# A change to a kernel

A Trainium2 kernel in Tile. Each change is traced through the code before it is run; then its result is given, and at the end why.

## The inputs

From the reference program:

~~~python
D_MODEL = 1024
BATCH = 1
SEQ = 512
DEPTH = 2
GRID_W = 64
CTX_LEN = 256
EPS = 1e-6
NEG_INF = -1e30
D_A = 512
CONV_A = 31
H_B = 8
DH_B = 64
D_B = H_B * DH_B
NA_ROWS = 8
NA_COLS = 16
H_C = 4
DK_C = 128
DV_C = 128
D_CQK = H_C * DK_C
D_CV = H_C * DV_C
SHORT_CONV = 4
SC_PAD_L = SHORT_CONV // 2
SC_PAD_R = SHORT_CONV - 1 - SC_PAD_L
CHUNK = 64
ROPE_BASE = 10000.0
N_BRANCH = 3
D_FF = 2816
FFN_CONV = 3
N_IN = 2 * D_A + 3 * D_B + 2 * D_CQK + 2 * D_CV + 4 * H_C + N_BRANCH * D_MODEL
kernel_name = "hybrid_conv_na_gdn_flow_block"
_drawn_inputs = setup_inputs
def setup_inputs(seed: int = 0) -> dict:
    key = jax.random.key(seed)
    ks = jax.random.split(key, 32)
    f32 = jnp.float32
    def nrm(k, shape, scale):
        return jax.random.normal(k, shape, f32) * scale
    def gain(k, shape):
        return 1.0 + 0.02 * jax.random.normal(k, shape, f32)
    a_init = jax.random.uniform(ks[17], (DEPTH, 2, H_C), f32, 1.0, 16.0)
    dt = jnp.exp(jax.random.uniform(ks[18], (DEPTH, 2, H_C), f32, math.log(1e-3), math.log(1e-1)))
    return {
        "x": nrm(ks[0], (BATCH, SEQ, D_MODEL), 1.0),
        "c": nrm(ks[1], (BATCH, D_MODEL), 1.0),
        "ctx": nrm(ks[2], (BATCH, CTX_LEN, D_MODEL), 1.0),
        "c_ctx": nrm(ks[3], (D_MODEL,), 1.0),
        "ada_w": nrm(ks[4], (DEPTH, D_MODEL, 6 * D_MODEL), 0.5 * D_MODEL ** -0.5),
        "ada_b": nrm(ks[5], (DEPTH, 6 * D_MODEL), 0.01),
        "norm1_g": gain(ks[6], (DEPTH, D_MODEL)),
        "norm2_g": gain(ks[7], (DEPTH, D_MODEL)),
        "w_in": nrm(ks[8], (DEPTH, D_MODEL, N_IN), D_MODEL ** -0.5),
        "conv_a_w": nrm(ks[9], (DEPTH, CONV_A, D_A), CONV_A ** -0.5),
        "conv_a_b": nrm(ks[10], (DEPTH, D_A), 0.01),
        "ln_a_g": gain(ks[11], (DEPTH, D_A)),
        "ln_a_b": nrm(ks[12], (DEPTH, D_A), 0.01),
        "qn_g": gain(ks[13], (DEPTH, DH_B)),
        "kn_g": gain(ks[14], (DEPTH, DH_B)),
        "rpb": nrm(ks[15], (DEPTH, H_B, 2 * NA_ROWS - 1, 2 * NA_COLS - 1), 0.1),
        "conv_c_w": nrm(ks[16], (DEPTH, SHORT_CONV, 2 * D_CQK + D_CV), SHORT_CONV ** -0.5),
        "a_log": jnp.log(a_init),
        "dt_bias": dt + jnp.log(-jnp.expm1(-dt)),
        "onorm_g": gain(ks[19], (DEPTH, DV_C)),
        "w_branch": nrm(ks[20], (DEPTH, N_BRANCH, D_A, D_MODEL), D_A ** -0.5),
        "w_out": nrm(ks[21], (DEPTH, D_MODEL, D_MODEL), D_MODEL ** -0.5),
        "ffn_up": nrm(ks[22], (DEPTH, D_MODEL, 2 * D_FF), D_MODEL ** -0.5),
        "ffn_conv_w": nrm(ks[23], (DEPTH, FFN_CONV, 2 * D_FF), FFN_CONV ** -0.5),
        "ffn_conv_b": nrm(ks[24], (DEPTH, 2 * D_FF), 0.01),
        "ffn_down": nrm(ks[25], (DEPTH, D_FF, D_MODEL), D_FF ** -0.5),
    }
def setup_inputs(seed=0):
    import zlib
    import numpy as np
    out = dict(_drawn_inputs(seed))
    spreads = {}
    factors = {'ctx': 2.889,
     'ada_b': 3.936,
     'norm1_g': 8.0,
     'norm2_g': 6.403,
     'conv_a_b': 64.0,
     'ln_a_g': 64.0,
     'ln_a_b': 200.0,
     'qn_g': 8.0,
     'kn_g': 8.0,
     'rpb': 30.149,
     'onorm_g': 8.0,
     'ffn_conv_b': 23.761}
    for name, (base, spread) in spreads.items():
        noise = np.random.default_rng([zlib.crc32(name.encode()), seed]).standard_normal(out[name].shape)
        drawn = base * np.exp(spread * noise) if base else spread * noise
        out[name] = jnp.asarray(drawn.astype(out[name].dtype))
    for name, factor in factors.items():
        out[name] = (out[name] * factor).astype(out[name].dtype)
    return out
~~~

## The kernel

This version passes the check below. Parts that the changes do not touch are left out, as marked.

~~~python
from collections import deque
from contextlib import ExitStack
import numpy as np
import concourse.bass as bass
import concourse.tile as tile
from concourse import mybir
F32 = mybir.dt.float32
F32R = mybir.dt.float32r
I32 = mybir.dt.int32
AF = mybir.ActivationFunctionType
ALU = mybir.AluOpType
AX = mybir.AxisListType
PSUM = bass.MemoryType.PSUM
DRAM = bass.MemoryType.DRAM
NL, NX, NT = 512, 256, 768
DEPTH = 2
EPS = 1e-6
NEG = -1e30
GW = 64
NFF = 22
FF_PARTS = ((0, 5), (5, 10), (10, 14), (14, 18), (18, 22))
WCOL = 1088
TAP_SPLIT = ((25, 25, 50), (40, 40, 80))
FILL = dict(e=3.5, sub=38.0, y32=1.0, t32=2.5, y64=1.0, t64=1.0, a=0.4, b=0.6, c=0.4, d=0.6, out=1.5, pre=2.5, att=2.5)
K_ID, K_TF, K_TB, K_MF, K_MB = (128 * i for i in range(5))
K_S1024, K_S32, K_SEL = 640, 672, 704
K_N = 706
_PAR = [("n1", 8), ("n2", 8), ("cab", 4), ("lag", 4), ("lab", 4), ("qn", 1), ("kn", 1), ("alog", 8), ("dtb", 8),
        ("ong", 128), ("caw", 124), ("ccw", 48), ("ffw", 132), ("ffb", 44), ("adab", 48)]
P_OFF, P_N = {}, 0
# ... lines 31 to 33 left out
def _rsqrt(nc, sm, x, n, name):
    V = nc.vector
    w = 128 if n > 24 else 24
    bf = 1 if w == 128 else 2
    t = sm.tile([128, w], F32, tag=f"rs{w}t", name=name + "t", bufs=bf)[:, :n]
    y = sm.tile([128, w], F32, tag=f"rs{w}{name}", name=name + "y", bufs=bf)[:, :n]
    V.tensor_scalar(t.bitcast(I32), x.bitcast(I32), 1, None, ALU.arith_shift_right)
    V.tensor_scalar(y.bitcast(I32), t.bitcast(I32), -1, 0x5F3759DF, ALU.mult, ALU.add)
    for _ in range(3):
# ... lines 43 to 46 left out
class Net:
    def __init__(self, tc, A, out, dbg=None):
        self.tc, self.nc, self.A, self.out, self.dbg = tc, tc.nc, A, out, dbg
        self.queue, self.live, self.primed = deque(), None, None
    def dump(self, name, ap):
        if self.dbg is not None and name in self.dbg:
            self.nc.sync.dma_start(self.dbg[name], ap)
    def run(self):
        tc, nc, A = self.tc, self.nc, self.A
        with ExitStack() as es:
            pool = lambda n, b, **k: es.enter_context(tc.tile_pool(name=n, bufs=b, **k))
# ... lines 58 to 66 left out
            kc = self.cst.tile([128, K_N], F32, name="kc")
# ... lines 68 to 70 left out
            self.nrm = self.cst.tile([128, 96], F32, name="nrm")
            self.par = self.cst.tile([128, DEPTH, P_N], F32, name="par")
            self.xsrc = {"l": A["xT"], "c": A["cxT"]}
            self.open_zx()
            self.x = {"l": [], "c": []}
            parts = (("l", 0, NL), ("c", 0, NX))
            def load_x(s, n):
                for k in range(8):
                    t = self.zx.tile([128, n], F32, tag=f"z{s}{k}", name=f"x{s}{k}")
                    nc.sync.dma_start(t, self.xsrc[s][k])
                    self.x[s].append(t)
            with tc.tile_pool(name="start", bufs=1) as sp:
# ... lines 83 to 106 left out
    def open_zx(self):
        self.zes = ExitStack()
        self.zx = self.zes.enter_context(self.tc.tile_pool(name="zx", bufs=1, side="right"))
    def p(self, l, name):
        a, b = P_OFF[name]
        return self.par[:, l, a:b]
    def bank(self, name="b"):
        return self.pb.tile([128, 512], F32, tag="b", name=name)
    def acc(self, name="m"):
        return self.pm.tile([128, 512], F32, tag="m", name=name)
    def raw(self, src, n):
        r = self.wp.tile([128, WCOL], F32, tag="raw", name="raw", bufs=2)
        self.nc.sync.dma_start(r[:, :n], src)
        return r
    def wunit(self, src, n):
        r = self.raw(src, n)
        hi = self.wp.tile([128, WCOL], F32R, tag="whi", name="whi")
        lo = self.wp.tile([128, WCOL], F32R, tag="wlo", name="wlo")
        self.nc.scalar.copy(hi[:, :n], r[:, :n])
        self.nc.vector.tensor_sub(lo[:, :n], r[:, :n], hi[:, :n])
        return hi, lo
    def mm_b(self, outs, w, xs):
        n = len(xs[0])
        for k in range(n):
            wk = w(k)
            for i, (a, b) in enumerate(((0, 0), (0, 1), (1, 0))):
                for o, x in zip(outs, xs):
                    self.nc.tensor.matmul(o, wk[a], x[k][b], start=(k == 0 and i == 0), stop=(k == n - 1 and i == 2))
    def mm_a(self, o, x, w):
        n = len(x)
        for k in range(n):
            wk = w(k)
            for i, (a, b) in enumerate(((0, 0), (0, 1), (1, 0))):
                self.nc.tensor.matmul(o, x[k][a], wk[b], start=(k == 0 and i == 0), stop=(k == n - 1 and i == 2))
    def pair_tiles(self, s, k):
        n = NL if s == "l" else NX
        hi = self.act.tile([128, n], F32R, tag=f"h{s}{k}", name=f"h{s}{k}")
        lo = self.act.tile([128, n], F32R, tag=f"o{s}{k}", name=f"o{s}{k}")
        return hi, lo
    def ada_setup(self):
        nc = self.nc
        c = self.sm.tile([128, 16], F32, name="c")
        th = self.sm.tile([128, 16], F32, name="th0")
        nc.sync.dma_start(c, self.A["c2"])
        nc.scalar.activation(th, c, AF.Tanh, scale=0.5)
        nc.vector.scalar_tensor_tensor(th, th, 1.0, c, ALU.add, ALU.mult)
        self.csl = self.cst.tile([128, 8, 32], F32, name="csl")
        nc.vector.memset(self.csl, 0.0)
        nc.vector.tensor_scalar(self.csl[:, :, 0:2], th.rearrange("p (k r) -> p k r", r=2), 0.5, None, ALU.mult)
        self.mc = [self.cst.tile([128, 48, 2], F32, name=f"mc{l}") for l in range(DEPTH)]
    def ada_steps(self, l, chunks, pool=None):
        nc = self.nc
        halves = [(n, h) for n in chunks for h in range(2)]
        ring, st = [], {}
        def load(i):
            if i < len(halves):
                n, h = halves[i]
                r = (pool or self.wp).tile([128, 4, 512], F32, tag="ar", name="ar", bufs=8 if pool else 1)
                nc.sync.dma_start(r, self.A["ada_w"][l, 512 * h:512 * h + 512, 512 * n:512 * n + 512]
                                  .rearrange("(k p) c -> p k c", p=128))
                ring.append(r)
        def step(i):
            n, h = halves[i]
            if i == 0:
                for j in range(2 if pool else 1):
                    load(j)
            if h == 0:
                st["ps"] = self.bank("ada")
            ps, r = st["ps"], ring[i]
            for k in range(4):
                nc.tensor.matmul(ps[32 * k:32 * k + 32, :], self.csl[:, 4 * h + k, :], r[:, k, :], start=h == 0, stop=h == 1)
            load(i + (2 if pool else 1))
            if h == 0:
                return
            ev = self.tp.tile([128, 512], F32, tag="t0", name="adae")
            nc.scalar.copy(ev, ps)
            for j in range(4):
                nc.tensor.transpose(ps[:, 128 * j:128 * j + 128], ev[:, 128 * j:128 * j + 128], self.ident)
            m = self.mc[l][:, 4 * n:4 * n + 4, :]
            nc.vector.tensor_reduce(m, ps.rearrange("p (a k r) -> p a r k", a=4, k=4)[:, :, 0:2, :], AX.X, ALU.add)
            nc.vector.tensor_tensor(m, m, self.p(l, "adab")[:, 4 * n:4 * n + 4].unsqueeze(2).to_broadcast([128, 4, 2]),
                                    ALU.add)
        return [lambda i=i: step(i) for i in range(len(halves))]
    def ada_gain(self, l, which, gname, k0=0, k1=8):
        g = self.sm.tile([128, 8, 2], F32, tag="gain", name="gain")
        self.nc.vector.scalar_tensor_tensor(
            g[:, k0:k1, :], self.mc[l][:, 8 * which + k0:8 * which + k1, :], 1.0,
            self.p(l, gname)[:, k0:k1].unsqueeze(2).to_broadcast([128, k1 - k0, 2]), ALU.add, ALU.mult)
        return g
    def new_h(self, streams=(("l", NL), ("c", NX))):
        return {s: [self.pair_tiles(s, k) for k in range(8)] for s, _ in streams}
    def norm_stat(self, x, part):
        nc, kc = self.nc, self.kc
        s, a, e = part
        n = e - a
        q = n // 4
        ps = self.bank("nps")
        for k in range(8):
            sq = self.tp.tile([128, 512], F32, tag="t1", name="sq")
            nc.scalar.activation(sq[:, :n], x[s][k][:, a:e], AF.Square)
            g = 32 * (k % 4)
            nc.tensor.matmul(ps[g:g + 32, :n], kc[:, K_S1024:K_S1024 + 32], sq[:, :n], start=k < 4, stop=k >= 4)
        pe = self.tp.tile([128, 512], F32, tag="t0", name="npe")
        nc.scalar.copy(pe[:, :n], ps[:, :n])
        p2 = self.bank("nps2")
        for g in range(4):
            nc.tensor.matmul(p2[32 * g:32 * g + 32, :q], kc[:, K_S32:K_S32 + 32], pe[:, q * g:q * g + q],
                             start=True, stop=True)
        ms = self.sm.tile([128, 128], F32, tag="ms", name="ms", bufs=1)
        nc.vector.tensor_scalar(ms[:, :q], p2[:, :q], EPS, None, ALU.add)
        r = _rsqrt(nc, self.sm, ms[:, :q], q, "nr")
        rb = self.bank("nrb")
        for g in range(4):
            nc.tensor.matmul(rb[:, q * g:q * g + q], self.ident[:, 32 * g:32 * g + 1].to_broadcast([128, 128]), r,
                             start=True, stop=True)
        return rb
    def norm_scale(self, t, x, part, rb, gain, k0, k1):
        s, a, e = part
        r_ = 0 if s == "l" else 1
        for k in range(k0, k1):
            self.nc.vector.scalar_tensor_tensor(t[s][k][:, a:e], x[s][k][:, a:e], gain[:, k, r_:r_ + 1], rb[:, :e - a],
                                                ALU.mult, ALU.mult)
    def norm_shift(self, l, t, h, part, shift, k0, k1):
        nc = self.nc
        s, a, e = part
        r_ = 0 if s == "l" else 1
        for k in range(k0, k1):
            hi, lo = h[s][k]
            sh = self.mc[l][:, 8 * shift + k, r_:r_ + 1]
            nc.scalar.activation(hi[:, a:e], t[s][k][:, a:e], AF.Identity, bias=sh)
            nc.vector.scalar_tensor_tensor(lo[:, a:e], t[s][k][:, a:e], sh, hi.bitcast(F32)[:, a:e], ALU.add, ALU.subtract)
    def norm_apply(self, l, x, h, part, rb, gain, shift):
        s = part[0]
        for k in range(8):
            t = {s: {k: self.tp.tile([128, 512], F32, tag="t1", name="nt")[:, :x[s][k].shape[1]]}}
            self.norm_scale(t, x, part, rb, gain, k, k + 1)
            self.norm_shift(l, t, h, part, shift, k, k + 1)
    def layer(self, l):
        nc, tc = self.nc, self.tc
        last = l == DEPTH - 1
        self.l, self.last = l, last
        dr = lambda n, sh: self.dr.tile(sh, F32, tag=n, name=n)
        self.d_ya, self.d_yc = dr("ya", [4, 128, NT]), dr("yc", [4, 128, NT])
# ... lines 250 to 256 left out
        with tc.tile_pool(name=f"cv{l}", bufs=1) as self.cp:
            with tc.tile_pool(name=f"head{l}", bufs=1) as self.hp:
                with tc.tile_pool(name=f"pre{l}", bufs=2) as self.ep:
# ... lines 260 to 262 left out
                na, mg = self.na_units(), self.mg_units()
                n3 = len(na) // 3
                self.queue = deque()
                for i in range(4):
                    self.queue.append(self.conv_a_proj(i))
                    self.queue.extend(na[n3 * i:n3 * i + n3])
                self.queue.append(self.na_finish())
                after_na = len(mg)
                ada = [self.step(f) for f in self.ada_steps(0, range(4, 12))] if l == 0 else []
                ln = [self.conv_a_norm(t) for t in range(2 if last else 0, 6)]
                mg[8:8] = []
                for i, f in enumerate(mg):
                    self.queue.append(f)
                    if ada:
                        self.queue.append(ada.pop(0))
                    if len(mg) - i <= len(ln):
                        self.queue.append(ln.pop(0))
                self.live = None
                with tc.tile_pool(name=f"gdn{l}", bufs=1) as self.gp:
                    self.marks = []
                    for pr in range(2):
                        self.gdn_core(pr)
            while self.na_left:
                self.fill(0.1)
            taps = [f for c in range(4) for f in self.conv_a_taps(c)]
            self.open_zx()
            with tc.tile_pool(name=f"att{l}", bufs=2) as self.ap:
                self.attention(taps)
                self.fill(1e9)
        with tc.tile_pool(name=f"mrg{l}", bufs=2) as self.ap:
            self.z = {s: [self.zx.tile([128, n], F32, tag=f"z{s}{k}", name=f"z{s}{k}") for k in range(8)]
                      for s, n in self.streams()}
            yc, ya = self.merge_prep(2, 0), self.merge_prep(0, 1)
            self.merge(2, yc, True)
# ... lines 297 to 299 left out
            self.out_proj()
        self.todo = [] if last else self.ada_steps(1, range(12))
        self.ffn()
        if last:
            self.zes.close()
    def one(self):
        if self.todo:
            self.todo.pop(0)()
    def step(self, f):
        yield 0.0
        f()
        yield 1.0
    def fill(self, us):
        q = self.queue
        while us > 0 and (q or self.live):
            if self.live is None:
                self.live = q.popleft()
                if self.live is not self.primed:
                    next(self.live)
                self.primed = q[0] if q else None
# ... lines 320 to 325 left out
    def mm_gen(self, outs, w, xs):
        n, t = len(xs[0]), sum(o.free_size() for o in outs) * 3 / 2400
        for k in range(n):
            wk = w(k)
            for i, (a, b) in enumerate(((0, 0), (0, 1), (1, 0))):
                for o, x in zip(outs, xs):
                    self.nc.tensor.matmul(o, wk[a], x[k][b], start=(k == 0 and i == 0), stop=(k == n - 1 and i == 2))
            yield t
    def proj_gen(self, src, both):
        hi, lo = self.wunit(src, 1024)
        yield 0.0
        ss = (("l", NL), ("c", NX)) if both else (("l", NL),)
        ps = {s: self.acc("pj" + s) for s, _ in ss}
        yield from self.mm_gen([ps[s][:, :n] for s, n in ss],
                               lambda k: (hi[:, 128 * k:128 * k + 128], lo[:, 128 * k:128 * k + 128]),
                               [self.h[s] for s, _ in ss])
        return {s: ps[s][:, :n] for s, n in ss}
    def parts(self):
        return (("l", 0, 256), ("l", 256, NL)) if self.last else (("l", 0, NL), ("c", 0, NX))
    def streams(self):
        return (("l", NL),) if self.last else (("l", NL), ("c", NX))
    def sl(self, s):
        return slice(NX, NT) if s == "l" else slice(0, NX)
    def proj_b(self, src, both):
        hi, lo = self.wunit(src, 1024)
        ss = (("l", NL), ("c", NX)) if both else (("l", NL),)
        ps = {s: self.acc("pj" + s) for s, _ in ss}
        self.mm_b([ps[s][:, :n] for s, n in ss],
                  lambda k: (hi[:, 128 * k:128 * k + 128], lo[:, 128 * k:128 * k + 128]), [self.h[s] for s, _ in ss])
        return {s: ps[s][:, :n] for s, n in ss}
    def conv_a_proj(self, c):
        nc, l = self.nc, self.l
        ga = yield from self.proj_gen(self.A["w_b"][l, 4 + c], not self.last)
        aa = yield from self.proj_gen(self.A["w_b"][l, c], not self.last)
        for s, n in self.streams():
            th = self.tp.tile([128, 512], F32, tag="t1", name="th")
            nc.scalar.activation(th[:, :n], ga[s], AF.Tanh, scale=0.5)
            nc.vector.scalar_tensor_tensor(th[:, :n], th[:, :n], 1.0, aa[s], ALU.add, ALU.mult)
            nc.sync.dma_start(self.d_cy[c][:, self.sl(s)], th[:, :n])
    def conv_a_taps(self, c):
# ... lines 366 to 370 left out
        def tap(k):
            if k == 0:
                if c == 0:
                    self.caw = self.sm.tile([128, 124], F32, tag="caw", name="caw", bufs=1)
                    nc.vector.tensor_scalar(self.caw, self.p(l, "caw"), 0.5, None, ALU.mult)
                y = st["y"] = cp.tile([128, wd], F32, tag="yp", name="yp")
                a = st["a"] = cp.tile([128, n], F32, tag="ca", name="ca")
# ... lines 378 to 395 left out
    def conv_a_norm(self, t):
        nc, l, tp = self.nc, self.l, self.tp
        cs = slice(128 * t, 128 * t + 128)
        f4 = lambda a: a.rearrange("p (c n) -> p c n", n=128)
        yield 0.0
        a = tp.tile([128, 512], F32, tag="t0", name="lnx")
        nc.sync.dma_start(f4(a), self.d_ca[:, :, cs].rearrange("c p n -> p c n"))
        b = self.bank("lnT")
        for c in range(4):
            nc.tensor.transpose(b[:, 128 * c:128 * c + 128], a[:, 128 * c:128 * c + 128], self.ident)
        yield 0.5
        st = self.sm.tile([128, 6], F32, tag="bst", name="bst")
        mv = self.sm.tile([128, 2], F32, tag="bmv", name="bmv")
        nc.vector.bn_stats(st, b)
        nc.vector.bn_aggr(mv, st)
        ve = self.sm.tile([128, 1], F32, tag="bve", name="bve")
        nc.vector.tensor_scalar(ve, mv[:, 1:2], EPS, None, ALU.add)
        r = _rsqrt(nc, self.sm, ve, 1, "lnr")
        x = tp.tile([128, 512], F32, tag="t1", name="xn")
        nc.vector.tensor_scalar(x, b, mv[:, 0:1], r, ALU.subtract, ALU.mult)
        b = self.bank("lnB")
        yield 0.0
        for c in range(4):
            nc.tensor.transpose(b[:, 128 * c:128 * c + 128], x[:, 128 * c:128 * c + 128], self.ident)
        yield 0.5
        v = tp.tile([128, 512], F32, tag="t0", name="lv")
        th = tp.tile([128, 512], F32, tag="t1", name="lth")
        for c in range(4):
            nc.scalar.activation(v[:, 128 * c:128 * c + 128], b[:, 128 * c:128 * c + 128], AF.Identity,
                                 scale=self.p(l, "lag")[:, c:c + 1], bias=self.p(l, "lab")[:, c:c + 1])
        nc.scalar.activation(th, v, AF.Tanh, scale=0.5)
        nc.vector.scalar_tensor_tensor(th, th, 1.0, v, ALU.add, ALU.mult)
        nc.sync.dma_start(self.d_ya[:, :, cs].rearrange("c p n -> p c n"), f4(th))
    def htok(self, t):
        s, o = ("c", 128 * t) if t < 2 else ("l", 128 * t - NX)
        return [(a[:, o:o + 128], b[:, o:o + 128]) for a, b in self.h[s]]
    def units_a(self, name, i, wd):
        us = [self.wunit(self.A[name][self.l, 2 * i + j], 4 * wd) for j in range(2)]
        return lambda k, a=0, b=wd: tuple(x[:, wd * (k % 4) + a:wd * (k % 4) + b] for x in us[k // 4])
    def na_units(self):
        w = {}
        def unit(i, t):
            kind, half = i % 3, i // 3
            if i not in w:
                w[i] = self.units_a("w_a", i, 256)
            yield 0.0
            ps = self.acc("na")
            x = self.htok(t)
            for k in range(8):
# ... lines 445 to 448 left out
            ev = self.tp.tile([128, 256], F32, tag="ev", name="ev", bufs=3)
            self.nc.scalar.copy(ev, ps[:, :256])
            if kind < 2:
                sq = self.tp.tile([128, 512], F32, tag="t1", name="nsq")
# ... lines 453 to 458 left out
        return [unit(i, t) for i in range(6) for t in range(6)
                if not (self.last and t < 2 and i % 3 == 0)]
    def na_finish(self):
        yield 0.0
        self.na_left = False
        lo = 16 if self.last else 0
        n = self.nrm[:, lo:]
        self.nc.vector.tensor_scalar(n, n, 1.0 / 64, EPS, ALU.mult, ALU.add)
        r = _rsqrt(self.nc, self.sm, n, 96 - lo, "nr")
        self.nc.vector.tensor_copy(n, r)
    def og_proj(self):
        nc, l = self.nc, self.l
        self.db = self.hp.tile([128, 6, 16], F32, name="db")
        for i in range(2):
            wd = 272 if i == 0 else 256
            w = self.units_a("w_g0" if i == 0 else "w_g1", 0, wd)
            for t in (2, 3, 4, 5, 0, 1):
                ps = self.acc("og")
                if self.last and t < 2:
                    if i == 0:
                        self.mm_a(ps[:, 256:272], self.htok(t), lambda k: w(k, 256, 272))
# ... lines 480 to 484 left out
                ev = self.tp.tile([128, 256], F32, tag="ev", name="ev", bufs=3)
# ... lines 486 to 490 left out
    def gates(self):
        nc, l, V, S = self.nc, self.l, self.nc.vector, self.nc.scalar
        sm, hp, db, kc = self.sm, self.hp, self.db, self.kc
        t = lambda n: sm.tile([128, 8, 6], F32, tag=n, name=n, bufs=1)
        keep = lambda n: hp.tile([128, 8, 6], F32, name=n)
# ... lines 496 to 498 left out
        V.tensor_tensor(x, db[:, :, 0:8].rearrange("p t e -> p e t"), col("dtb"), ALU.add)
        V.scalar_tensor_tensor(e, x, -1.0, x, ALU.mult, ALU.min)
        S.activation(e, e, AF.Exp)
        V.tensor_scalar(u, e, 1.0, None, ALU.add)
# ... lines 503 to 511 left out
        na = sm.tile([128, 8], F32, tag="gna", name="gna")
# ... lines 513 to 530 left out
        row = sm.tile([48, 128], F32, tag="grow", name="grow", bufs=1)
        S.copy(row, b2[0:48, 0:128])
        nc.sync.dma_start(self.d_row, row)
    def gdn_proj(self):
        nc, l, V, S = self.nc, self.l, self.nc.vector, self.nc.scalar
# ... lines 536 to 538 left out
        rope = ep.tile([128, 1024], F32, tag="rope", name="rope", bufs=1)
        nc.sync.dma_start(rope, self.A["rope"])
        def first(h, i, nm, both):
# ... lines 542 to 544 left out
            tk = ep.tile([128, 6, 128], F32, tag="tok", name="tok", bufs=4)
            wc = lambda j: w[:, 4 * m + j:4 * m + j + 1]
            us = []
            for s, n in ss:
                a = ep.tile([128, 512], F32, tag="cc", name="cc")
                u = ep.tile([128, 512], F32, tag="cu", name="cu", bufs=4)
# ... lines 551 to 559 left out
        def second(tk, us, ss, nm, h, both):
# ... lines 561 to 571 left out
            bt = ep.tile([128, 4, 128], F32, tag="rb", name="rb", bufs=1)
# ... lines 573 to 580 left out
            ss_ = self.sm.tile([128, 6], F32, tag="l2", name="l2")
            sq = ep.tile([128, 128], F32, tag="l2q", name="l2q")
# ... lines 583 to 592 left out
        def third(tk, ss, nm, h):
            if nm == "v":
                return
            xT = hp.tile([128, NT], F32, tag=f"{nm}T{h}", name=f"{nm}T{h}")
            for s, n in ss:
                b = self.bank("xT")
                f0 = 2 if s == "l" else 0
                for t in range(n // 128):
                    nc.tensor.transpose(b[:, 128 * t:128 * t + 128], tk[:, f0 + t, :], self.ident)
                S.copy(xT[:, self.sl(s)], b[:, :n])
            (self.qT if nm == "q" else self.kT)[h] = xT
        pend = []
        for step in range(15):
# ... lines 606 to 616 left out
    def gdn_core(self, pr):
        nc, l, V, S, Gp, T = self.nc, self.l, self.nc.vector, self.nc.scalar, self.nc.gpsimd, self.nc.tensor
        gp, kc = self.gp, self.kc
        E = gp.tile([128, 24, 128], F32, tag="E", name="E")
        Am = gp.tile([128, 24, 128], F32, tag="A", name="A")
# ... lines 622 to 624 left out
        for hh in range(2):
            h = 2 * pr + hh
            Ds = []
            for d in range(2):
                D = gp.tile([128, 1024], F32, tag="D", name="D", bufs=3)[:, 0:768].rearrange("p (t c) -> p t c", c=128)
# ... lines 630 to 661 left out
        tk = [gp.tile([128, 1024], F32, tag="D", name=f"tk{i}", bufs=3) for i in range(3)]
# ... lines 663 to 667 left out
        def tok(kind, hh, t):
            q = 6 * (2 * hh + (kind == "k")) + t
            return tk[q // 8][:, 128 * (q % 8):128 * (q % 8) + 128]
        oa = [gp.tile([128, 6, 128], F32, tag=f"oa{hh}", name=f"oa{hh}") for hh in range(2)]
        order = ((0, 1, 2, 3, 4, 5), (1, 0, 5, 4, 3, 2))
        Sst, seen = {}, set()
        for step in range(6):
# ... lines 675 to 678 left out
            E_ = lambda x: 12 * x[1] + 6 * x[0] + x[2]
            col = lambda x: slice(128 * x[2], 128 * x[2] + 128)
            for x in us:
                hh, d, t = x
                bk[x] = self.bank("ch")
                if step < 5:
                    kd[x] = gp.tile([128, 128], F32, tag="kd", name="kd", bufs=4)
                    S.activation(kd[x], tok("k", hh, t), AF.Copy, scale=cl(self.bd, x))
                ys[x] = tok("v", hh, t)
                if step > 0:
# ... lines 689 to 691 left out
                    ys[x] = gp.tile([128, 128], F32, tag="y", name="y", bufs=4)
                    V.scalar_tensor_tensor(ys[x], part(x, 0), cl(self.neG, x), tok("v", hh, t), ALU.mult, ALU.add)
            self.fill(FILL["a"])
            for x in us:
                T.matmul(part(x, 1), E[:, E_(x), :], ys[x], start=True, stop=True)
                vn[x] = gp.tile([128, 128], F32, tag="vn", name="vn", bufs=4)
                S.activation(vn[x], part(x, 1), AF.Copy, scale=cl(self.beta, x))
            self.fill(FILL["b"])
            for x in us:
                hh, d, t = x
                if step < 5:
                    T.matmul(part(x, 2), kd[x], vn[x], start=True, stop=True)
                    if step == 0:
                        Sst[hh, d] = gp.tile([128, 128], F32, tag=f"S{hh}{d}", name="S")
# ... lines 706 to 727 left out
        for hh in range(2):
            h = 2 * pr + hh
            o = oa[hh]
            sg = gp.tile([128, 6, 128], F32, tag=("Td", "TA")[hh], name="sgr")
            nc.sync.dma_start(sg[:, c0:6, :], self.d_sg[128 * c0:, 128 * h:128 * h + 128]
                              .rearrange("(t p) c -> p t c", p=128))
            ss_ = self.sm.tile([128, 6], F32, tag="on", name="on")
            for t in range(c0, 6):
                sq = gp.tile([128, 128], F32, tag="y", name="osq", bufs=4)
# ... lines 737 to 742 left out
            for s, n in self.streams():
# ... lines 744 to 747 left out
                ev = gp.tile([128, 768], F32, tag="Y", name="oev")
                S.copy(ev[:, :n], b[:, :n])
                nc.sync.dma_start(self.d_yc[h][:, self.sl(s)], ev[:, :n])
    def gdn_inverse(self, E):
        nc, V, S, T, gp = self.nc, self.nc.vector, self.nc.scalar, self.nc.tensor, self.gp
        de, dt, dR = self.d_e
        Eb = gp.tile([128, 1024], F32, tag="D", name="Eb", bufs=3)
        Tt = gp.tile([128, 1024], F32, tag="D", name="Tt", bufs=3)
        Tf = gp.tile([128, 1024], F32, tag="D", name="Tf", bufs=3)
        Tm = gp.tile([128, 768], F32, tag="Y", name="Tm")
# ... lines 758 to 780 left out
        Td = gp.tile([128, 24, 32], F32, tag="Td", name="Td")
        TA = gp.tile([128, 12, 64], F32, tag="TA", name="TA")
# ... lines 783 to 790 left out
        Y = gp.tile([128, 12, 64], F32, tag="Y", name="Y")
# ... lines 792 to 802 left out
        tb, rb = self.bank("it"), self.bank("ir")
# ... lines 804 to 818 left out
        Y2 = gp.tile([128, 12, 64], F32, tag="Y", name="Y2")
# ... lines 820 to 842 left out
    def mg_units(self):
        nc, l = self.nc, self.l
        def unit(m):
            ps = yield from self.proj_gen(self.A["w_b"][l, 20 + m], not self.last)
            for s, n in self.streams():
                ev = self.tp.tile([128, 512], F32, tag="t1", name="mge")
                nc.scalar.activation(ev[:, :n], ps[s], AF.Tanh, scale=0.5)
                nc.sync.dma_start(self.d_mg[m][:, self.sl(s)], ev[:, :n])
        return [unit(m) for m in list(range(0, 8)) + list(range(16, 24)) + list(range(8, 16))]
    def attention(self, taps):
        nc, l, V, S, Gp, T = self.nc, self.l, self.nc.vector, self.nc.scalar, self.nc.gpsimd, self.nc.tensor
        ap, sm = self.ap, self.sm
        qT = ap.tile([128, 4, NT], F32, tag="qT", name="aqT", bufs=1)
        kT = ap.tile([128, 4, NT], F32, tag="kT", name="akT", bufs=1)
        gk = sm.tile([128, 2], F32, tag="gk", name="gk")
        for i, f in enumerate((-0.125, 0.125)):
            V.scalar_tensor_tensor(gk[:, i:i + 1], self.p(l, "qn"), f, self.p(l, "kn"), ALU.mult, ALU.mult)
        for t in range(6):
            for kind, dst in ((0, qT), (1, kT)):
                if self.last and t < 2 and kind == 0:
                    continue
                if t >= 2:
                    x = self.zx.tile([128, 512], F32, tag=f"zl{2 * (t - 2) + kind}", name="ax")
                else:
                    x = ap.tile([128, 512], F32, tag="P", name="ax", bufs=4)
# ... lines 868 to 891 left out
        for t in range(2):
            v = ap.tile([128, 512], F32, tag=f"vc{t}", name=f"vc{t}", bufs=1)
# ... lines 894 to 896 left out
        for o in (0, 16, 8, 24, 40, 32, 48):
            v = ap.tile([128, 512], F32, tag=f"vl{o}", name=f"vl{o}", bufs=1)
# ... lines 899 to 901 left out
        self.d_yb = self.dr.tile([4, 128, NT], F32, tag="yb", name="yb")
        ys = {}
        def front(s, hp, g, hh):
            rows = slice(64 * hh, 64 * hh + 64)
            tiny = lambda nm: sm.tile([128, 1], F32, tag=nm, name=nm, bufs=3)
            nm, ls = tiny("nm"), tiny("ls")
            P = ap.tile([128, 512], F32, tag="P", name="P", bufs=4)
# ... lines 909 to 913 left out
            else:
                n = 512
                bias = ap.tile([128, 256], F32, tag="bias", name="bias", bufs=3)
# ... lines 917 to 929 left out
        def turn(s, P):
            n = 512 if s == "l" else 256
            b = self.bank("PT")
            for k in range(n // 128):
                T.transpose(b[:, 128 * k:128 * k + 128], P[:, 128 * k:128 * k + 128], self.ident)
            pt = ap.tile([128, 512], F32, tag="pt", name="pt", bufs=4)
            S.copy(pt[:, :n], b[:, :n])
            return pt
        def values(s, hp, g, pts):
# ... lines 939 to 948 left out
            if g == (3 if s == "l" else 1):
                ev = self.tp.tile([128, 512], F32, tag="t0", name="yev")
# ... lines 951 to 969 left out
    def merge_prep(self, br, slot):
        nc, S, V = self.nc, self.nc.scalar, self.nc.vector
        src = (self.d_ya, self.d_yb, self.d_yc)[br]
        y = {}
        for s, n in self.streams():
            y[s] = []
            for c in range(4):
                t = self.ap.tile([128, 512], F32, tag="yr", name="yr")
                nc.sync.dma_start(t[:, :n], src[c][:, self.sl(s)])
                hi, lo = self.pair_tiles(s, 4 * slot + c)
                S.copy(hi, t[:, :n])
                V.tensor_sub(lo, t[:, :n], hi)
                y[s].append((hi, lo))
        return y
    def merge(self, br, y, first=False):
        nc, l, V, S = self.nc, self.l, self.nc.vector, self.nc.scalar
        for q in range(4):
            hi, lo = self.wunit(self.A["w_br"][l, br, q], 1024)
            for j in range(2):
                m = 2 * q + j
                ps = {s: self.acc("mb" + s) for s, _ in self.streams()}
                self.mm_b([ps[s][:, :n] for s, n in self.streams()],
                          lambda k: tuple(x[:, 512 * j + 128 * k:512 * j + 128 * k + 128] for x in (hi, lo)),
                          [y[s] for s, _ in self.streams()])
                for s, n in self.streams():
                    th = self.ap.tile([128, 512], F32, tag="mth", name="mth")
                    nc.sync.dma_start(th[:, :n], self.d_mg[8 * br + m][:, self.sl(s)])
                    if first:
                        V.scalar_tensor_tensor(self.z[s][m], th[:, :n], 1.0, ps[s][:, :n], ALU.add, ALU.mult)
                    else:
                        V.scalar_tensor_tensor(th[:, :n], th[:, :n], 1.0, ps[s][:, :n], ALU.add, ALU.mult)
                        V.tensor_add(self.z[s][m], self.z[s][m], th[:, :n])
    def out_proj(self):
        nc, l, V, S = self.nc, self.l, self.nc.vector, self.nc.scalar
        zs = {}
        for s, n in self.streams():
            zs[s] = []
            for k in range(8):
                hi = self.ap.tile([128, n], F32R, tag=f"zh{s}{k}", name=f"zh{s}{k}", bufs=1)
                lo = self.ap.tile([128, n], F32R, tag=f"zo{s}{k}", name=f"zo{s}{k}", bufs=1)
                S.copy(hi, self.z[s][k])
                V.tensor_sub(lo, self.z[s][k], hi)
                zs[s].append((hi, lo))
        m2 = self.sm.tile([128, 8, 2], F32, tag="m2", name="m2")
        V.tensor_scalar(m2, self.mc[l][:, 16:24, :], 0.25, None, ALU.mult)
        g2 = self.ada_gain(l, 4, "n2")
        self.x = {s: [self.zx.tile([128, n], F32, tag=f"z{s}{m}", name=f"xm{s}{m}") for m in range(8)]
                  for s, n in self.streams()}
        self.h = self.new_h(self.streams())
        for part in self.parts():
            s, a, e = part
            r_ = 0 if s == "l" else 1
            for m in range(8):
                hi, lo = self.wunit(self.A["w_o"][l, m], 1024)
                ps = self.acc("wo")
                self.mm_b([ps[:, :e - a]], lambda k: (hi[:, 128 * k:128 * k + 128], lo[:, 128 * k:128 * k + 128]),
                          [[(u[:, a:e], v[:, a:e]) for u, v in zs[s]]])
                xo = self.ap.tile([128, 512], F32, tag="yr", name="xo")
                nc.sync.dma_start(xo[:, :e - a], self.xsrc[s][m][:, a:e])
                V.scalar_tensor_tensor(self.x[s][m][:, a:e], ps[:, :e - a], m2[:, m, r_:r_ + 1], xo[:, :e - a],
                                       ALU.mult, ALU.add)
            self.norm_apply(l, self.x, self.h, part, self.norm_stat(self.x, part), g2, 3)
    def ffn(self):
        nc, l, V, S = self.nc, self.l, self.nc.vector, self.nc.scalar
        fw, fb = self.p(l, "ffw"), self.p(l, "ffb")
        ss = self.streams()
        with self.tc.tile_pool(name=f"ffn{l}", bufs=2) as fp:
            def conv(m, ps, which):
                res = {}
                for s, n in ss:
                    p = ps[s]
                    a = fp.tile([128, n], F32, tag=f"{which}{s}", name=f"{which}{s}")
                    S.activation(a, p[:, :n], AF.Identity, scale=fw[:, 3 * m + 1:3 * m + 2], bias=fb[:, m:m + 1])
                    V.scalar_tensor_tensor(a[:, 1:n], p[:, 0:n - 1], fw[:, 3 * m:3 * m + 1], a[:, 1:n], ALU.mult, ALU.add)
                    V.scalar_tensor_tensor(a[:, 0:n - 1], p[:, 1:n], fw[:, 3 * m + 2:3 * m + 3], a[:, 0:n - 1],
                                           ALU.mult, ALU.add)
                    res[s] = a
                return res
            def up(i):
                res, ws, pss = [], [], []
                groups = [[p] for p in self.parts()] if i == 0 else [[(s, 0, n) for s, n in ss]]
                for m, pool, tag in ((i, self.pm, "m"), (NFF + i, self.pb, "b")):
                    ws.append(self.wunit(self.A["f_up"][l, m], 1024))
                    pss.append({s: pool.tile([128, 512], F32, tag=tag, name="up" + s) for s, _ in ss})
                    if i:
                        self.up_mm(ws[-1], pss[-1], groups[0])
                        res.append(conv(m, pss[-1], "gv"[len(res)]))
                        self.one()
                if i == 0:
                    for g in groups:
                        for w, ps in zip(ws, pss):
                            self.up_mm(w, ps, g)
                    res = [conv(i, pss[0], "g"), conv(NFF + i, pss[1], "v")]
                return res
            def down(k0, k1, hid, streams, after=None):
                for m in range(8):
                    hi, lo = self.wunit(self.A["f_dn"][l, m, :, k0:k1, :], 128 * (k1 - k0))
                    ps = {s: self.acc("dn" + s) for s, _ in streams}
                    self.mm_b([ps[s][:, :n] for s, n in streams],
                              lambda k: (hi[:, 128 * k:128 * k + 128], lo[:, 128 * k:128 * k + 128]),
                              [hid[s] for s, _ in streams])
                    for s, n in streams:
                        r_ = 0 if s == "l" else 1
                        V.scalar_tensor_tensor(self.x[s][m], ps[s][:, :n], self.mc[l][:, 40 + m, r_:r_ + 1], self.x[s][m],
                                               ALU.mult, ALU.add)
                        if after:
                            nc.sync.dma_start(after[s][m], self.x[s][m])
                    self.one()
            for k0, k1 in FF_PARTS:
                hid = {s: [] for s, _ in ss}
                for i in range(k0, k1):
                    g, v = up(i)
                    for s, n in ss:
                        S.activation(g[s], g[s], AF.Silu)
                        V.tensor_tensor(v[s], g[s], v[s], ALU.mult)
                        hi = fp.tile([128, n], F32R, tag=f"fh{s}", name=f"fh{s}", bufs=9)
                        lo = fp.tile([128, n], F32R, tag=f"fl{s}", name=f"fl{s}", bufs=9)
                        S.copy(hi, v[s])
                        V.tensor_sub(lo, v[s], hi)
                        hid[s].append((hi, lo))
                if k1 < NFF:
                    down(k0, k1, hid, ss)
                elif self.last:
                    down(k0, k1, hid, ss, {"l": self.out})
                else:
                    while self.todo:
                        self.one()
                    g1 = self.ada_gain(l + 1, 1, "n1")
                    self.xsrc = {q: self.dr.tile([8, 128, w], F32, tag="x" + q, name="x" + q) for q, w in ss}
                    self.h = self.new_h()
                    for s, n in ss:
                        down(k0, k1, hid, ((s, n),), self.xsrc)
                        p = (s, 0, n)
                        self.norm_apply(l + 1, self.x, self.h, p, self.norm_stat(self.x, p), g1, 0)
    def up_mm(self, w, ps, parts):
        hi, lo = w
        self.mm_b([ps[s][:, a:e] for s, a, e in parts], lambda k: (hi[:, 128 * k:128 * k + 128], lo[:, 128 * k:128 * k + 128]),
                  [[(u[:, a:e], v[:, a:e]) for u, v in self.h[s]] for s, a, e in parts])
def _consts():
    k = np.zeros((128, K_N), np.float32)
# ... lines 1110 to 1125 left out
    C = np.concatenate([cr, cr, cc, cc], 1).reshape(4, 128, 128).transpose(1, 0, 2)
    S = np.concatenate([-sr, sr, -sc, sc], 1).reshape(4, 128, 128).transpose(1, 0, 2)
    rope = np.concatenate([C.reshape(128, 512), S.reshape(128, 512)], 1).astype(np.float32)
    return k, rope
def _layout(a):
    f = np.float32
    c = np.ascontiguousarray
    L = DEPTH
# ... lines 1134 to 1143 left out
    par = {"n1": colm(a["norm1_g"]), "n2": colm(a["norm2_g"]), "cab": colm(a["conv_a_b"]), "lag": colm(a["ln_a_g"]),
           "lab": colm(a["ln_a_b"]), "qn": np.tile(a["qn_g"], (1, 2))[:, :, None], "kn": np.tile(a["kn_g"], (1, 2))[:, :, None],
# ... lines 1146 to 1176 left out
_SHAPES = None
def build(nc, arrays, dbg=None):
    A = {n: nc.dram_tensor(n, v.shape, mybir.dt.from_np(v.dtype), kind="ExternalInput").ap() for n, v in arrays.items()}
    out = nc.dram_tensor("out_0_dram", (8, 128, NL), F32, kind="ExternalOutput").ap()
    d = None
    if dbg:
        d = {n: nc.dram_tensor("dbg_" + n, s, F32, kind="ExternalOutput").ap() for n, s in dbg.items()}
    with tile.TileContext(nc) as tc:
        Net(tc, A, out, d).run()
def kernel(**inputs):
    import concourse.bacc as _bacc
    from concourse.bass_utils import run_bass_kernel_spmd as _run
    arrays = _layout({k: np.asarray(v) for k, v in inputs.items()})
    nc = _bacc.Bacc("TRN2", target_bir_lowering=False, num_devices=1)
    build(nc, arrays)
    r = _run(nc, [arrays], core_ids=[0])
    got = np.asarray(r.results[0]["out_0_dram"])
    return np.ascontiguousarray(got.reshape(1024, NL).T).reshape(1, NL, 1024)
~~~

## The check

Each version is built for the chip and then run in the instruction-level simulator with its race detector on. The run must end, and the outputs must be finite and agree with the reference within bounds. A version can fail by a data race, a semaphore race, a deadlock, NaN or inf, wrong values, a read of memory that it has not written, or a refusal by the build. The simulator fills memory that was never written with NaN and refuses most reads of bytes that still belong to an earlier tile. Tile gives a tile its slot at its first write; tiles of one tag take their slots in the order in which the code first writes them, while other ready work may be reordered; a deadlock over slots is found when the kernel is built.

## Change 1, to the kernel above

~~~diff
--- before.py
+++ after.py
@@ -20,6 +20,7 @@
 NFF = 22
 FF_PARTS = ((0, 5), (5, 10), (10, 14), (14, 18), (18, 22))
 WCOL = 1088
+LAST_PARTS = ((("l", 0, 256), ("c", 0, 256)), (("l", 256, 512),))
 TAP_SPLIT = ((25, 25, 50), (40, 40, 80))
 FILL = dict(e=3.5, sub=38.0, y32=1.0, t32=2.5, y64=1.0, t64=1.0, a=0.4, b=0.6, c=0.4, d=0.6, out=1.5, pre=2.5, att=2.5)
 K_ID, K_TF, K_TB, K_MF, K_MB = (128 * i for i in range(5))
@@ -268,7 +269,7 @@
                     self.queue.extend(na[n3 * i:n3 * i + n3])
                 self.queue.append(self.na_finish())
                 after_na = len(mg)
-                ada = [self.step(f) for f in self.ada_steps(0, range(4, 12))] if l == 0 else []
+                ada = [self.step(f) for f in self.ada_steps(0, range(4, 10))] if l == 0 else []
                 ln = [self.conv_a_norm(t) for t in range(2 if last else 0, 6)]
                 mg[8:8] = []
                 for i, f in enumerate(mg):
@@ -297,13 +298,17 @@
             yb = self.merge_prep(1, 0)
             self.merge(0, ya)
             self.merge(1, yb)
+            if l == 0:
+                self.todo = self.ada_steps(0, (10, 11)) + self.ada_steps(1, range(8))
+                self.spare = self.ada_steps(1, (8, 9, 10, 11))
+            else:
+                self.todo = self.spare
             self.out_proj()
-        self.todo = [] if last else self.ada_steps(1, range(12))
         self.ffn()
         if last:
             self.zes.close()
-    def one(self):
-        if self.todo:
+    def one(self, n=1):
+        for _ in range(min(n, len(self.todo))):
             self.todo.pop(0)()
     def step(self, f):
         yield 0.0
@@ -472,7 +477,7 @@
         for i in range(2):
             wd = 272 if i == 0 else 256
             w = self.units_a("w_g0" if i == 0 else "w_g1", 0, wd)
-            for t in (2, 3, 4, 5, 0, 1):
+            for t in ((2, 3, 0, 1, 4, 5) if self.last else (2, 3, 4, 5, 0, 1)):
                 ps = self.acc("og")
                 if self.last and t < 2:
                     if i == 0:
@@ -1028,7 +1033,9 @@
                 nc.sync.dma_start(xo[:, :e - a], self.xsrc[s][m][:, a:e])
                 V.scalar_tensor_tensor(self.x[s][m][:, a:e], ps[:, :e - a], m2[:, m, r_:r_ + 1], xo[:, :e - a],
                                        ALU.mult, ALU.add)
-            self.norm_apply(l, self.x, self.h, part, self.norm_stat(self.x, part), g2, 3)
+            rb = self.norm_stat(self.x, part)
+            self.one(2)
+            self.norm_apply(l, self.x, self.h, part, rb, g2, 3)
     def ffn(self):
         nc, l, V, S = self.nc, self.l, self.nc.vector, self.nc.scalar
         fw, fb = self.p(l, "ffw"), self.p(l, "ffb")
@@ -1061,20 +1068,20 @@
                             self.up_mm(w, ps, g)
                     res = [conv(i, pss[0], "g"), conv(NFF + i, pss[1], "v")]
                 return res
-            def down(k0, k1, hid, streams, after=None):
+            def down(k0, k1, hid, parts, after=None):
                 for m in range(8):
                     hi, lo = self.wunit(self.A["f_dn"][l, m, :, k0:k1, :], 128 * (k1 - k0))
-                    ps = {s: self.acc("dn" + s) for s, _ in streams}
-                    self.mm_b([ps[s][:, :n] for s, n in streams],
-                              lambda k: (hi[:, 128 * k:128 * k + 128], lo[:, 128 * k:128 * k + 128]),
-                              [hid[s] for s, _ in streams])
-                    for s, n in streams:
+                    ps = [self.acc("dn")[:, :e - a] for _, a, e in parts]
+                    self.mm_b(ps, lambda k: (hi[:, 128 * k:128 * k + 128], lo[:, 128 * k:128 * k + 128]),
+                              [[(u[:, a:e], v[:, a:e]) for u, v in hid[s]] for s, a, e in parts])
+                    for p, (s, a, e) in zip(ps, parts):
                         r_ = 0 if s == "l" else 1
-                        V.scalar_tensor_tensor(self.x[s][m], ps[s][:, :n], self.mc[l][:, 40 + m, r_:r_ + 1], self.x[s][m],
-                                               ALU.mult, ALU.add)
+                        x = self.x[s][m][:, a:e]
+                        V.scalar_tensor_tensor(x, p, self.mc[l][:, 40 + m, r_:r_ + 1], x, ALU.mult, ALU.add)
                         if after:
-                            nc.sync.dma_start(after[s][m], self.x[s][m])
-                    self.one()
+                            nc.sync.dma_start(after[s][m][:, a:e], x)
+                    if not after:
+                        self.one()
             for k0, k1 in FF_PARTS:
                 hid = {s: [] for s, _ in ss}
                 for i in range(k0, k1):
@@ -1087,20 +1094,23 @@
                         S.copy(hi, v[s])
                         V.tensor_sub(lo, v[s], hi)
                         hid[s].append((hi, lo))
+                whole = [(s, 0, n) for s, n in ss]
                 if k1 < NFF:
-                    down(k0, k1, hid, ss)
+                    down(k0, k1, hid, whole)
                 elif self.last:
-                    down(k0, k1, hid, ss, {"l": self.out})
+                    down(k0, k1, hid, whole, {"l": self.out})
                 else:
-                    while self.todo:
-                        self.one()
+                    self.one(100)
+                    self.todo = self.spare
                     g1 = self.ada_gain(l + 1, 1, "n1")
                     self.xsrc = {q: self.dr.tile([8, 128, w], F32, tag="x" + q, name="x" + q) for q, w in ss}
                     self.h = self.new_h()
-                    for s, n in ss:
-                        down(k0, k1, hid, ((s, n),), self.xsrc)
-                        p = (s, 0, n)
-                        self.norm_apply(l + 1, self.x, self.h, p, self.norm_stat(self.x, p), g1, 0)
+                    for parts in LAST_PARTS:
+                        down(k0, k1, hid, parts, self.xsrc)
+                        for p in parts:
+                            rb = self.norm_stat(self.x, p)
+                            self.one(1)
+                            self.norm_apply(l + 1, self.x, self.h, p, rb, g1, 0)
     def up_mm(self, w, ps, parts):
         hi, lo = w
         self.mm_b([ps[s][:, a:e] for s, a, e in parts], lambda k: (hi[:, 128 * k:128 * k + 128], lo[:, 128 * k:128 * k + 128]),
~~~

### Trace

1. Hunks in the diff's order.
 - `LAST_PARTS`: new constant with three parts, (l,0,256), (c,0,256), then (l,256,512).
 - `layer`: the queued ada steps of layer 0 shrink from chunks 4..11 to 4..9.
 - `layer`: `self.todo` is set before `out_proj`. For l == 0 it holds layer 0 chunks 10 and 11 plus layer 1 chunks 0..7, with `self.spare` holding layer 1 chunks 8..11. For l == 1, `self.todo = self.spare`. The old assignment before `ffn` goes.
 - `one(n)`: pops up to n steps.
 - `og_proj`: new token order in the last layer.
 - `out_proj`: `self.one(2)` between `norm_stat` and `norm_apply`.
 - `down`: takes parts, slices x, hid and the DMA, and calls `one()` only without `after`.
 - `ffn` tail: `self.one(100)`, `self.todo = self.spare`, and one step per part of `LAST_PARTS`.

2. Columns of `mc`. A chunk n ends with a reduce into `self.mc[l][:, 4 * n:4 * n + 4, :]`, so chunk 8 gives columns 32..35, chunk 9 gives 36..39, chunks 10 and 11 give 40..47. `halves` has two entries per chunk, and the step with h == 0 stops at `return`, so only the h == 1 step writes `mc`.

3. Are layer 0's columns ready? The queue holds 12 steps and the mg loop has 24 turns, so all are appended, and `self.fill(1e9)` drains them before the merge. `out_proj` reads columns 16..23 (chunks 4, 5) and, through `ada_gain(l, 4, "n2")`, columns 32..39 (chunks 8, 9). Shift 3 is columns 24..31 (chunks 6, 7). All are in 4..9. Gate columns 40..47 come from the first four entries of `todo`. `parts()` has two parts in layer 0, and `self.one(2)` per part runs exactly four. `down` reads `40 + m` later, in `ffn`. Closed by that count of four.

4. Are layer 1's first columns ready at the end of layer 0's ffn? Sixteen steps for chunks 0..7 remain. Part one of `FF_PARTS` alone calls `one()` 8 times in `up` (i = 1..4, twice) and 8 times in `down`, and `self.one(100)` takes any rest. `g1` reads columns 8..15 and shift 0 reads columns 0..7. These are chunks 0..3, all complete.

5. The new slices in `down`. First trip of `LAST_PARTS`: two `acc` tiles of 256 columns, with hid slices [0:256] for both streams. Second trip: one tile, hid slice [256:512]. Each of the 512 and 256 columns of x is updated once, and `after[s][m][:, a:e]` covers all of `xsrc`. For part (l,256,512), `norm_apply` makes a t1 tile 512 wide (`x[s][k].shape[1]`), and `norm_scale` writes and `norm_shift` reads only [256:512]. `rb[:, :e - a]` is 256 wide, as `norm_stat` filled it. `self.h` columns are each written once. The operands are views of the same tiles as before: a PSUM input, an SBUF scalar and an SBUF output on VectorE, which are legal there. This closes.

6. How many spare steps run in layer 0? After `self.todo = self.spare` the list has 8 entries in the order 8h0, 8h1, 9h0, 9h1, 10h0, 10h1, 11h0, 11h1. `down` is called with `after=self.xsrc`, so `if not after` skips its `one()`. The loop over parts runs `self.one(1)` after (l,0,256): 8h0. After (c,0,256): 8h1, writing columns 32..35. After (l,256,512): 9h0, which fills the bank and returns without touching `mc`. That makes three of eight. Columns 36..39 of `mc[1]` are unwritten at the end of layer 0.

7. Does anything run 9h1 before its column is read in layer 1? `pop(0)` works in place, so `self.spare` keeps the five left, and `self.todo = self.spare` in layer 1 restores the same list. Callers of `one` in the printed code are `up`, `down`, `out_proj` and the ffn tail. In layer 1, before `out_proj`, the printed queue takes ada steps only `if l == 0`, and the merges call none. Some lines of `layer`, `attention` and `gdn_core` are left out, but the old code first assigned `todo` only after `out_proj` in the printed lines, and no hunk adds a call there.

8. The read in layer 1. In `out_proj`, `g2 = self.ada_gain(l, 4, "n2")` stands before the loop over parts. With k0 = 0, k1 = 8 it reads `self.mc[l][:, 32:40, :]`. Columns 32..35 hold chunk 8; columns 36..39 have had no writer. The first `self.one(2)` of layer 1, which would run 9h1 and 10h0, is traced afterwards, inside the first part. Could the scheduler bring that write forward? It tracks dependencies in code order, so the later reduce into columns 36..39 waits for the read rather than the reverse. The read therefore takes place first on every schedule.

9. What those bytes hold. `mc` is a `cst` tile kept for the whole run. `ada_setup` only allocates it, and the `memset` there is on `csl`. So columns 36..39 were never written, and the simulator supplies NaN. `scalar_tensor_tensor` adds 1 and multiplies by the norm gain, so if the read went through, `gain[:, 4:8]` would be NaN, and `norm_scale` would carry it into h for k = 4..7, then into every up projection and the output.

10. The held bank. 9h0 leaves its `ada` bank open from the end of layer 0 until 9h1 in layer 1, so the `b` tag has one slot fewer through layer 1. Does this lock up? `gdn_core` takes a `ch` bank per unit, and the size of that pool is in left-out lines. Layer 0 already holds an ada bank across mg units and hence across parts of `gdn_core`, with the halves queued in turn. The printed chains of different x are separate, so one can finish and free its bank. A deadlock is possible but not shown.

11. Zeroed accumulation in that bank: 9h0 uses `start` on four separate 32-partition quadrants and 9h1 has `start` False. The Trainium skill's PSUM page makes `has_written` one bit per quadrant and column, so the held sums survive while the tile keeps its bank. Closed.

12. `og_proj` order: each token still has its own `ps` and the same set of six is covered. The left-out evacuation lines are not judged. `ar` has one slot in `wp`, and the loads run one step ahead within one list, with no load past the end, so the concatenated lists do not collide.

13. Weighing. The certain fault is step 8: three spare steps are run where four are needed before `ada_gain(1, 4, "n2")`, so half a chunk's columns are read with no writer. It holds on every schedule. The bank held across layer 1 is a lesser possibility of deadlock. The forecast is a read of never-written memory, in the gain of layer 1's second norm.

Verdict before the run: it reads memory that it has not written, or goes out of bounds (chance of passing: 4 in 100).

### Result

The version read memory that it had not written, or went out of bounds.

~~~text
RuntimeError: Attempt to read data for sbuf tensor mc1_87 (id: 10) accessed memory that's partially uninitialized
~~~

## Trying a fix

Step 8 of the trace found this fault: mc1_87 is the tile `mc1`, and "partially uninitialized" fits columns 32..35 written and 36..39 not. A repair has to finish chunk 9 in layer 0; two steps per part also close each bank.

~~~diff
--- before.py
+++ after.py
@@ -1110,5 +1110,5 @@
                         for p in parts:
                             rb = self.norm_stat(self.x, p)
-                            self.one(1)
+                            self.one(2)
                             self.norm_apply(l + 1, self.x, self.h, p, rb, g1, 0)
     def up_mm(self, w, ps, parts):
~~~

Three parts now run six spare steps, so chunks 8, 9 and 10 are complete before `ada_gain(1, 4, "n2")`, and chunk 11 follows in `out_proj`, before `ffn` reads it. No `ada` bank stays open across layers. The risk is slots: each pair runs while `rb` holds a bank, as it already does in `out_proj`. The preloaded `ar` tile waits through layer 1 without another user. The left-out lines under the new `og_proj` order remain a lesser doubt. Chance of passing: 88 in 100.

The patched version passed the check.

The run confirms that six spare half-steps in layer 0's tail write columns 36..39 in time; it was not run on a chip. The patch cures the fault and keeps the spreading, but two more of the eight half-steps, chunk 10, leave layer 1's `out_proj`. "A repair has to finish chunk 9 in layer 0" is too strict: finishing it in layer 1 before `ada_gain(l, 4, "n2")` would also do.

## Why change 1 failed

The rule is the check's own: a version can fail by a read of memory that it has not written, and splitting work into deferred steps does not excuse the read from having its writer first. Before the change, the calls of `one()` in layer 0's `up` and `down`, with `while self.todo:` in the tail to take any rest, ran every half-step of `self.ada_steps(1, range(12))`, so all of `mc[1]` was written before layer 1 began.

By the code a chip would be harmed too (not run): the gain for k = 4..7 would be formed from whatever bytes lay there, giving wrong values downstream.

The trace in hindsight. The forecast was right, by the right cause. Steps 6 and 8 decided it, and both hold. Step 13's "half a chunk's columns" is wrong: the reduce in 9h1 writes all four columns of chunk 9 at once, so the whole chunk's columns 36..39 were unwritten, half of the eight that the gain reads.

Step 10's doubt about a held `ada` bank rested on the left-out size of the bank pool. A deadlock over slots is found when the kernel is built, and the failing version got as far as a read in the run, so that bank caused none. The patched version does not hold it across layers, since each part runs both halves of a chunk. Step 12 left the evacuation lines of `og_proj` unjudged; the patched version passed with the new order in place.

To carry over. When deferred work is spread over a fixed number of call sites, count the pops before each consumer, halves included, and check that the step which really writes the consumer's columns has been issued before the read.
